# A change to a kernel

A Trainium2 kernel in Tile for eight cores. Each change is traced through the code before it is run; then its result is given, and at the end why.

## The inputs

From the reference program:

~~~python
D_MODEL = 2048
BATCH = 1
SEQ = 512
DEPTH = 1
HEAD_DIM = 64
A_Q_HEADS = 16
A_KV_HEADS = 4
A_GROUP = A_Q_HEADS // A_KV_HEADS
WINDOW = 128
B_HEADS = 16
BLOCK = 128
D_FF = ((8 * D_MODEL // 3 + 255) // 256) * 256
EPS = 1e-6
A_Q_W = A_Q_HEADS * HEAD_DIM
A_KV_W = A_KV_HEADS * HEAD_DIM
B_W = B_HEADS * HEAD_DIM
IN_SPLITS = (A_Q_W, A_KV_W, A_KV_W, B_W, B_W, B_W, D_MODEL, D_MODEL)
IN_WIDTH = sum(IN_SPLITS)
IN_OFFSETS = tuple(int(o) for o in np.cumsum(IN_SPLITS)[:-1])
kernel_name = "hybrid_swa_sink_stickbreaking_gated"
_drawn_inputs = setup_float32
def setup_float32(seed: int = 0) -> dict:
    key = jax.random.key(0)
    ks = jax.random.split(key, 12)
    f32 = jnp.float32
    def w(k, shape, fan_in):
        return jax.random.normal(k, shape, f32) * (fan_in ** -0.5)
    def gain(k, shape):
        return 1.0 + 0.02 * jax.random.normal(k, shape, f32)
    return {
        "x": jax.random.normal(ks[0], (BATCH, SEQ, D_MODEL), f32),
        "norm_mix_g": gain(ks[1], (DEPTH, D_MODEL)),
        "w_in": w(ks[2], (DEPTH, D_MODEL, IN_WIDTH), D_MODEL),
        "sink_logits": 0.5 * jax.random.normal(ks[3], (DEPTH, A_Q_HEADS), f32),
        "w_branch_a": w(ks[4], (DEPTH, A_Q_W, D_MODEL), A_Q_W),
        "w_branch_b": w(ks[5], (DEPTH, B_W, D_MODEL), B_W),
        "w_out": w(ks[6], (DEPTH, D_MODEL, D_MODEL), D_MODEL),
        "norm_ffn_g": gain(ks[7], (DEPTH, D_MODEL)),
        "w_ffn_in": w(ks[8], (DEPTH, D_MODEL, 2 * D_FF), D_MODEL),
        "w_ffn_down": w(ks[9], (DEPTH, D_FF, D_MODEL), D_FF),
        "norm_final_g": gain(ks[10], (D_MODEL,)),
    }
def setup_float32(seed=0):
    import zlib
    import numpy as np
    out = dict(_drawn_inputs(seed))
    spreads = {}
    factors = {'norm_mix_g': 5.139, 'sink_logits': 16.011, 'norm_ffn_g': 4.046, 'norm_final_g': 8.205}
    for name, (base, spread) in spreads.items():
        noise = np.random.default_rng([zlib.crc32(name.encode()), seed]).standard_normal(out[name].shape)
        drawn = base * np.exp(spread * noise) if base else spread * noise
        out[name] = __import__('jax').numpy.asarray(drawn.astype(out[name].dtype))
    for name, factor in factors.items():
        out[name] = (out[name] * factor).astype(out[name].dtype)
    return out
def setup_inputs():
    return {k: jnp.asarray(v).astype(jnp.bfloat16) for k, v in setup_float32(0).items()}
~~~

## The kernel

This version passes the check below.

~~~python
import numpy as np
from concourse import bass, mybir
BF = mybir.dt.bfloat16
F16 = mybir.dt.float16
F32 = mybir.dt.float32
ACTF = mybir.ActivationFunctionType
ALU = mybir.AluOpType
AX = mybir.AxisListType
PSUM = bass.MemoryType.PSUM
EIGHT = ("core_a", "core_b", "hbm")
D = 2048
KT = 16
S = 512
CH = 256
NEG = -1.0e30
EPS = 1e-6
def input_shard_spec():
    return {
        "x": (None, None, EIGHT),
        "norm_mix_g": (None, EIGHT),
        "sink_logits": (None, EIGHT),
        "w_branch_a": (None, None, EIGHT),
        "w_branch_b": (None, None, EIGHT),
        "w_out": (None, None, EIGHT),
        "norm_ffn_g": (None, EIGHT),
        "w_ffn_down": (None, None, EIGHT),
        "norm_final_g": (EIGHT,),
    }
def _bias_table():
    q = np.arange(128)[:, None]
    k = np.arange(256)[None, :]
    dist = 128 + q - k
    valid = (dist >= 0) & (dist < 128)
    tab = np.empty((8, 128, 2, 256), np.float32)
    for c in range(8):
        for h in range(2):
            slope = 2.0 ** (-8.0 * (2 * c + h + 1) / 16)
            tab[c, :, h, :] = np.where(valid, -slope * dist, NEG)
    return tab.reshape(8 * 128, 512)
def kernel(tc, ins, outs):
    nc = tc.nc
    out = outs[0]
    G = [list(range(8))]
    import contextlib
    es = contextlib.ExitStack()
    with es:
        P = lambda name, **kw: es.enter_context(tc.tile_pool(name=name, **kw))
        cst = P("cst", bufs=1)
        wts = P("wts", bufs=1)
        big = P("big", bufs=1)
        reg = P("reg", bufs=1)
        mgp = P("mgp", bufs=1)
        wk = P("wk", bufs=2)
        ps_mm = P("ps_mm", bufs=2, space=PSUM)
        ps_z = P("ps_z", bufs=4, space=PSUM)
        ps_pt = P("ps_pt", bufs=1, space=PSUM)
        ps_o = P("ps_o", bufs=1, space=PSUM)
        es.enter_context(tc.manual_schedule())
        def ld(dst, src):
            nc.sync.dma_start(out=dst, in_=src)
        xown = cst.tile([128, 4, 256], BF, name="xown")
        xr = ins["x"][0].rearrange("(t p) c -> p t c", p=128)
        for i in range(2):
            ld(xown[:, 2 * i:2 * i + 2, :], xr[:, 2 * i:2 * i + 2, :])
        gmb = cst.tile([128, 2], BF, name="gmb")
        nc.scalar.dma_start(out=gmb[:], in_=ins["norm_mix_g"][0].rearrange("(t p) -> p t", p=128))
        apid = nc.scalar.partition_id()
        ahalf = apid // 2
        pid = nc.sync.partition_id()
        half_pid = pid // 2
        nc.scalar.preload_act_table_set("natural_log_exp_and_others")
        identb = cst.tile([128, 128], BF, name="identb")
        nc.gpsimd.memset(identb[:], 0.0)
        nc.gpsimd.affine_select(
            out=identb[:], in_=identb[:], compare_op=ALU.not_equal, fill=1.0, base=0,
            pattern=[[-1, 128]], channel_multiplier=1,
        )
        ones = cst.tile([128, 128], BF, name="ones")
        nc.vector.memset(ones[:], 1.0)
        nones = cst.tile([128, 128], F16, name="nones")
        nc.vector.memset(nones[:], -1.0)
        mhalf = cst.tile([128, 4], F32, name="mhalf")
        nc.vector.memset(mhalf[:], -0.5)
        qp = {b: cst.tile([128, S], F16, name=f"qp{b}") for b in "AB"}
        vA = cst.tile([128, 4, 64], BF, name="vA")
        vB = cst.tile([128, 4, 128], BF, name="vB")
        w_in = ins["w_in"][0]
        def wcols(c0, n):
            return w_in[:, bass.ds(c0, n)].rearrange("(k p) c -> p k c", p=128)
        wq = {}
        for nm, o, n in (("qB", 0, 128), ("kB", 4096, 128), ("v", 8192, 192), ("qA", 14336, 128)):
            wq[nm] = reg.tile([128, KT, n], BF, name="w" + nm, offset=o)
        wg = [reg.tile([128, KT, 256], BF, name=f"wg{b}", offset=22528 + 8192 * b) for b in range(2)]
        def ghalf(pid_, t):
            return w_in[:, bass.ds(pid_ * 256 + 4608, 256)].rearrange("(r t p) c -> t p r c", t=2, p=128)[t]
        nc.scalar.dma_start(out=wg[0][:, 0:KT:2, :], in_=ghalf(apid, 0))
        def warm(n):
            wm = ps_o.tile([128, 512], F32, name="o")
            for _ in range(n):
                nc.tensor.matmul(
                    wm[:], lhsT=ones[:], rhs=ones[:].unsqueeze(1).broadcast_to([128, 4, 128]), start=True, stop=True
                )
        XS = 2.0 ** -6
        gms = cst.tile([128, 2], F32, name="gms")
        nc.vector.tensor_scalar_mul(gms[:], gmb[:], XS)
        hm = {(t, c): cst.tile([128, CH], F16, name=f"hm{t}{c}") for t, c in ((0, 0), (0, 1), (1, 1))}
        hms = cst.tile([128, CH // 2 + 4], F32, name="hm10")
        hm[1, 0] = hms[:, 0:CH // 2].bitcast(F16)
        ssx = hms[:, CH // 2:CH // 2 + 4]
        hT = {
            (t, c): reg.tile([128, 8, CH], F16, name=f"hT{t}{c}", offset=38912 + 8192 * t + 4096 * c)
            for t, c in ((0, 0), (0, 1), (1, 1))
        }
        hTs = cst.tile([128, 8, CH // 2 + 4], F32, name="hT10")
        hT[1, 0] = hTs[:, :, 0:CH // 2].bitcast(F16)
        ssxa = hTs[:, :, CH // 2:CH // 2 + 4]
        warm(4)
        xps = {}
        for c in range(2):
            for t in range(2):
                tp = ps_z.tile([128, CH], BF, name="z")
                for o in range(2):
                    nc.tensor.transpose(
                        tp[:, o * 128:(o + 1) * 128], xown[:, 2 * c + o, t * 128:(t + 1) * 128], identb[:]
                    )
                xps[t, c] = tp
                if t == 0:
                    nc.vector.tensor_scalar_mul(hm[0, c][:], tp[:], gms[:, 0:1])
                    if c == 1:
                        nc.vector.memset(wg[0][:, 1, 0:2], 0.0)
                elif c == 0:
                    nc.scalar.activation(hm[1, 0], tp[:], ACTF.Copy, scale=gms[:, 1:2])
        warm(8)
        xT = cst.tile([128, 2, S], BF, name="xT")
        junk = wts.tile([128, 4, 256], BF, name="jx", offset=16384)
        for i in range(4):
            if i < 2:
                nc.scalar.activation(junk[:, i, :], xown[:, i, :], ACTF.Square, accum_out=ssx[:, i:i + 1])
            else:
                nc.vector.scalar_tensor_tensor(
                    out=junk[:, i, :], in0=xown[:, i, :], scalar=1.0, in1=xown[:, i, :],
                    op0=ALU.mult, op1=ALU.mult, accum_out=ssx[:, i:i + 1],
                )
        for t, c in xps:
            if t and c:
                nc.scalar.activation(hm[1, 1][:], xps[1, 1][:], ACTF.Copy, scale=gms[:, 1:2])
            nc.scalar.copy(xT[:, t, c * CH:(c + 1) * CH], xps[t, c][:])
        def bcast(dst, src, pat):
            sm = sems.pop(0)
            inc = cc.remote_dma_broadcast_einops(dst, src, remote_sem=sm, repeat=pat)
            cc.wait_inc(sm, inc, acquire=[dst])
        def hold(tile_):
            nc.gpsimd.memset(tile_, 0.0)
        shared = [hT[0, 0][:], hT[0, 1][:], hTs[:], hT[1, 1][:]]
        with tc.collective(replica_groups=G, shared_outs=shared, sems=4) as cc:
            sems = list(cc.sems)
            bcast(hT[0, 0][:], hm[0, 0][:], "R p f -> S p R f")
            bcast(hT[0, 1][:], hm[0, 1][:], "R p f -> S p R f")
            bcast(hTs[:], hms[:], "R p f -> S p R f")
            hold(wg[0][:, 9, 0:2])
            bcast(hT[1, 1][:], hm[1, 1][:], "R p f -> S p R f")
            hold(wq["qA"][:, 0, 0:2])
        ntri = cst.tile([128, 128], F16, name="ntri")
        nc.gpsimd.affine_select(
            out=ntri[:], in_=nones[:], compare_op=ALU.is_ge, fill=0.0, base=0,
            pattern=[[-1, 128]], channel_multiplier=1,
        )
        maskB = cst.tile([128, 128], BF, name="maskB")
        nc.gpsimd.memset(maskB[:], 0.0)
        nc.gpsimd.affine_select(
            out=maskB[:], in_=maskB[:], compare_op=ALU.is_gt, fill=NEG, base=0,
            pattern=[[1, 128]], channel_multiplier=-1,
        )
        ident16 = cst.tile([128, 128], F16, name="ident16")
        nc.vector.tensor_copy(ident16[:], identb[:])
        def wcols_t(c0, n, t):
            return w_in[:, bass.ds(c0, n)].rearrange("(r t p) c -> t p r c", t=2, p=128)[t]
        for i in range(2):
            ld(wg[0][:, 8 * i + 1:8 * i + 8:2, :], ghalf(pid, 1)[:, 4 * i:4 * i + 4])
        for t in range(2):
            ld(wq["qA"][:, t::2, :], wcols_t(pid * 128, 128, t))
        ld(wq["v"][:, :, 0:64], wcols((pid % 2) * 256 + half_pid * 64 + 1024, 64))
        for t in range(2):
            ld(wq["v"][:, t::2, 64:192], wcols_t(pid * 128 + 3584, 128, t))
        ld(wq["qB"][:], wcols(pid * 128 + 1536, 128))
        ld(wq["kB"][:], wcols(pid * 128 + 2560, 128))
        bias = cst.tile([128, 2, 256], F32, name="bias")
        btab = nc.inline_tensor(_bias_table(), name="btab")
        ld(bias[:], btab[bass.ds(pid * 128, 128), :].rearrange("p (h k) -> p h k", h=2))
        sink = cst.tile([128, 2], BF, name="sink")
        ld(sink[:], ins["sink_logits"][0].partition_broadcast(128))
        gff = cst.tile([128, 2], BF, name="gff")
        ld(gff[:], ins["norm_ffn_g"][0].rearrange("(t p) -> p t", p=128))
        gfin = cst.tile([128, 256], BF, name="gfin")
        ld(gfin[:], ins["norm_final_g"][:].partition_broadcast(128))
        negsink = cst.tile([128, 2, 2], F32, name="negsink")
        sinkf = cst.tile([128, 2, 2], F32, name="sinkf")
        gfff = cst.tile([128, 2], F32, name="gfff")
        xTg = cst.tile([128, 2, S], F32, name="xTg")
        inv4 = cst.tile([128, 4], F32, name="inv4")
        epsx = cst.tile([128, 1], F32, name="epsx")
        nc.vector.memset(epsx[:], EPS * XS * XS)
        invx = cst.tile([128, S], F32, name="invx")
        def rms_x():
            ms = wk.tile([128, 4], F32, name="ms")
            nc.vector.tensor_reduce(out=ms[:], in_=ssxa.rearrange("p r o -> p o r"), axis=AX.X, op=ALU.add)
            nc.scalar.activation(inv4[:], ms[:], ACTF.Ln, scale=XS * XS / D, bias=epsx[:])
            nc.scalar.activation(inv4[:], inv4[:], ACTF.Exp, scale=-0.5)
            inv_split(inv4, invhl)
        invhl = cst.tile([128, 2, 4], BF, name="invhl")
        def inv_split(inv, hl):
            nc.vector.tensor_copy(hl[:, 0], inv[:])
            nc.vector.tensor_tensor(out=hl[:, 1], in0=inv[:], in1=hl[:, 0], op=ALU.subtract)
        def inv_spread(hl, ib):
            for o in range(hl.shape[2]):
                for m in range(2):
                    nc.tensor.matmul(
                        ib[:, o * 128:(o + 1) * 128], lhsT=hl[:, m, o:o + 1].broadcast_to([128, 128]), rhs=identb[:],
                        start=m == 0, stop=m == 1,
                    )
        def rms_spread():
            ib = ps_z.tile([128, S], F32, name="z")
            inv_spread(invhl, ib)
            nc.scalar.copy(invx[:], ib[:])
        kT = {b: cst.tile([128, S], F16, name=f"kT{b}") for b in "AB"}
        KS = [(t, r) for t in range(2) for r in range(8)]
        def mm_kb(acc, w, col, lo, hi):
            for n in range(lo, hi):
                t, r = KS[n]
                for c in range(2):
                    nc.tensor.matmul(
                        acc[:, c * CH:(c + 1) * CH], lhsT=w[:, 2 * r + t, col:col + 128], rhs=hT[t, c][:, r, :],
                        start=n == 0 and c == 0, stop=n == KT - 1 and c == 1,
                    )
                yield 0.262
        def q_evac(b, acc):
            nc.vector.scalar_tensor_tensor(
                out=qp[b][:], in0=acc[:], scalar=0.125, in1=invx[:], op0=ALU.mult, op1=ALU.mult,
            )
        def run(it):
            for _ in it:
                pass
        OTm = {(b, c): cst.tile([128, CH], BF, name=f"OTm{b}{c}") for b in "AB" for c in range(2)}
        OT = {}
        for i, (b, c) in enumerate(OTm):
            OT[b, c] = big.tile([128, 8, CH], BF, name=f"OT{b}{c}", offset=i * 4096)
        sg = [cst.tile([128, 4, CH], F16, name=f"sg{c}") for c in range(2)]
        def filler():
            for t in range(2):
                acc = ps_mm.tile([128, S], F32, name="mm")
                yield from mm_kb(acc, wg[1], t * 128, 0, 16)
                g_evac(1, t, acc)
        kvm = cst.tile([128, 4, 64], F16, name="kvm")
        kvall = big.tile([128, 8, 4, 64], F16, name="kvall", offset=0)
        kdup = cst.tile([128, 4, 128], F16, name="kdup")
        def project_v():
            for i0 in range(2):
                va = ps_mm.tile([128, 2, 192], F32, name="mm")
                for t in range(2):
                    for o in range(2):
                        for r in range(8):
                            nc.tensor.matmul(
                                va[:, o, :], lhsT=hT[t, i0][:, r, o * 128:(o + 1) * 128], rhs=wq["v"][:, 2 * r + t, :],
                                start=t == o == r == 0, stop=t == 1 and o == 1 and r == 7,
                            )
                for o in range(2):
                    i = 2 * i0 + o
                    nc.scalar.activation(kvm[:, i, :], va[:, o, 0:64], ACTF.Copy, scale=inv4[:, i:i + 1])
                for o in range(2):
                    i = 2 * i0 + o
                    nc.vector.tensor_scalar_mul(vB[:, i, :], va[:, o, 64:192], inv4[:, i:i + 1])
        def k_pick():
            for d in range(2):
                nc.scalar.copy(
                    kdup[:, :, 64 * d:64 * d + 64], kvall[:, bass.ds(ahalf * 2, 1), :, :].rearrange("p o i z -> p (o i) z")
                )
        def v_pick():
            nc.scalar.copy(vA[:], kvall[:, bass.ds(ahalf * 2 + 1, 1), :, :].rearrange("p o i z -> p (o i) z"))
        def kA_tr():
            tp = ps_pt.tile([128, 4, 128], F16, name="pt")
            for i in range(4):
                nc.tensor.transpose(tp[:, i, :], kdup[:, i, :], ident16[:])
            nc.scalar.copy(kT["A"][:], tp[:].rearrange("p i t -> p (i t)"))
        def g_evac(b, t, acc):
            for c in range(2):
                nc.vector.tensor_tensor(
                    out=sg[c][:, 2 * b + t, :], in0=acc[:, c * CH:(c + 1) * CH], in1=invx[:, c * CH:(c + 1) * CH],
                    op=ALU.mult,
                )
        FL = filler()
        spent = [0.0]
        def fill(us):
            end = spent[0] + us
            while spent[0] < end:
                v = next(FL, None)
                if v is None:
                    return
                spent[0] += v
        accg = [ps_mm.tile([128, S], F32, name="mm") for _ in range(2)]
        def mm_quarter(m, t, c, rs=range(8)):
            for r in rs:
                nc.tensor.matmul(
                    accg[m][:, c * CH:(c + 1) * CH], lhsT=wg[0][:, 2 * r + t, m * 128:(m + 1) * 128],
                    rhs=hT[t, c][:, r, :], start=t == 0 and c == 0 and r == 0, stop=t == 1 and c == 1 and r == 7,
                )
        for c in range(2):
            for m in range(2):
                mm_quarter(m, 0, c)
        for rs in (range(4), range(4, 8)):
            for m in range(2):
                mm_quarter(m, 1, 0, rs)
        rms_x()
        for m in range(2):
            mm_quarter(m, 1, 1)
        rms_spread()
        for m in range(2):
            g_evac(0, m, accg[m])
        acc = ps_z.tile([128, S], F32, name="z")
        run(mm_kb(acc, wq["qA"], 0, 0, 16))
        q_evac("A", acc)
        project_v()
        with tc.collective(replica_groups=G, shared_outs=[kvall[:]], sems=1, stream="kv") as cc:
            sems = list(cc.sems)
            bcast(kvall[:], kvm[:], "R p i z -> S p R i z")
            hold(wg[1][:, 0, 0:2])
        ld(wg[1][:], wcols(pid * 256 + 6656, 256))
        wbr = [reg.tile([128, 8, 256], BF, name=f"wbr{b}", offset=55296 + 4096 * b) for b in range(2)]
        ld(wbr[0][:], ins["w_branch_a"][0].rearrange("(k p) c -> p k c", p=128))
        ld(wbr[1][:], ins["w_branch_b"][0].rearrange("(k p) c -> p k c", p=128))
        wo = reg.tile([128, KT, 256], BF, name="wo", offset=63488)
        ld(wo[:], ins["w_out"][0].rearrange("(k p) c -> p k c", p=128))
        wfa = wts.tile([128, KT, 2, 256], BF, name="wfa", offset=0)
        wfb = wts.tile([128, KT, 896], BF, name="wfb", offset=16384)
        w_ff = ins["w_ffn_in"][0]
        def fcols(c0, n):
            return w_ff[:, bass.ds(c0, n)].rearrange("(k p) c -> p k c", p=128)
        for g in range(2):
            ld(wfa[:, :, g, :], fcols(pid * 704 + 5632 * g, 256))
        nc.vector.tensor_scalar_mul(negsink[:], sink[:].unsqueeze(1).broadcast_to([128, 2, 2]), -1.0)
        nc.vector.tensor_copy(sinkf[:], sink[:].unsqueeze(1).broadcast_to([128, 2, 2]))
        nc.vector.tensor_copy(gfff[:], gff[:])
        for t in range(2):
            nc.vector.tensor_scalar_mul(xTg[:, t, :], xT[:, t, :], gfff[:, t:t + 1])
        GR = [[3, 2], [1], [0]]
        units = [(h, g) for g in range(3) for h in range(2)]
        zt, segs_of, sp_of, a_of = {}, {}, {}, {}
        for u in units:
            segs, w = [], 0
            for kb in GR[u[1]]:
                segs.append((kb, w))
                w += S - 128 * kb
            segs_of[u] = (segs, w)
        Lt = {}
        def b_mask(*gs):
            for g in gs:
                for h in range(2):
                    zt[h, g] = ps_z.tile([128, S], F32, name="z")
                    for kb, o in segs_of[h, g][0]:
                        nc.tensor.matmul(
                            zt[h, g][:, o:o + 128], lhsT=identb[:], rhs=maskB[:], start=o == 0, stop=kb == GR[g][-1]
                        )
        def b_z(*gs):
            for g in gs:
                for kb, o in segs_of[0, g][0]:
                    for h in range(2):
                        hr = slice(64 * h, 64 * h + 64)
                        nc.tensor.matmul(
                            zt[h, g][:, o:o + S - 128 * kb], lhsT=kT["B"][hr, kb * 128:(kb + 1) * 128],
                            rhs=qp["B"][hr, kb * 128:S], start=False, stop=True, skip_group_check=True,
                        )
                for h in range(2):
                    u = h, g
                    n, w = units.index(u) % 4, segs_of[u][1]
                    Lt[u] = big.tile([128, S], F32, name=f"L{n}", offset=8192 + 2048 * n)
                    nc.vector.tensor_scalar_min(Lt[u][:, 0:w], zt[u][:, 0:w], 30.0)
        def b_log(*us):
            for u in us:
                L, w = Lt[u], segs_of[u][1]
                nc.scalar.activation(L[:, 0:w], L[:, 0:w], ACTF.Exp)
            for u in us:
                L, w = Lt[u], segs_of[u][1]
                nc.scalar.activation(L[:, 0:w], L[:, 0:w], ACTF.Ln, bias=1.0)
        def b_sp(u):
            h, g = u
            segs, w = segs_of[u]
            sp = mgp.tile([128, S], F16, name=f"sp{h}{g}", offset=1024 * (3 * h + g))
            nc.vector.tensor_tensor(out=sp[:, 0:w], in0=zt[u][:, 0:w], in1=Lt[u][:, 0:w], op=ALU.max)
            for kb, o in segs:
                sp_of[h, kb] = (sp, o)
        def b_back(u):
            h, g = u
            segs, w = segs_of[u]
            z = zt[u]
            for kb, o in segs:
                sp, so = sp_of[h, kb]
                n = S - 128 * kb
                later = [k2 for k2 in range(kb + 1, 4)]
                end = kb == segs[-1][0]
                nc.tensor.matmul(
                    z[:, o:o + n], lhsT=ntri[:], rhs=sp[:, so:so + n], start=False, stop=end and not later,
                    skip_group_check=True,
                )
                for k2 in later:
                    s2, o2 = sp_of[h, k2]
                    n2 = S - 128 * k2
                    nc.tensor.matmul(
                        z[:, o + n - n2:o + n], lhsT=nones[:], rhs=s2[:, o2:o2 + n2], start=False,
                        stop=end and k2 == 3, skip_group_check=True,
                    )
            a = mgp.tile([128, S], BF, name=f"a{h}{g}", offset=1024 * (6 + 3 * h + g))
            nc.scalar.activation(a[:, 0:w], z[:, 0:w], ACTF.Exp)
            for kb, o in segs:
                a_of[h, kb] = (a, o)
        def b_out():
            ob = ps_o.tile([128, S], F32, name="o")
            seq = sorted(a_of, key=lambda t: (t[1], t[0]))
            for n, (h, kb) in enumerate(seq):
                a, o = a_of[h, kb]
                nc.tensor.matmul(
                    ob[64 * h:64 * h + 64, kb * 128:S], lhsT=vB[:, kb, h * 64:h * 64 + 64], rhs=a[:, o:o + S - 128 * kb],
                    start=n < 2, stop=n >= len(seq) - 2,
                )
            for c in range(2):
                nc.vector.tensor_copy(OTm["B", c][:], ob[:, c * CH:(c + 1) * CH])
        ast = {}
        def a_score(pr):
            scs = [ps_z.tile([128, 2, 256], F32, name="z") for _ in range(2)]
            for o in range(2):
                i = 2 * pr + o
                ks = 128 if i == 0 else 0
                for h in range(2):
                    hr = slice(64 * h, 64 * h + 64)
                    nc.tensor.matmul(
                        scs[h][:, o, ks:256], lhsT=qp["A"][hr, i * 128:i * 128 + 128],
                        rhs=kT["A"][hr, 128 * (i - 1) + ks:128 * (i + 1)], start=True, stop=True,
                    )
            for o in range(2):
                i = 2 * pr + o
                ks = 128 if i == 0 else 0
                sb = reg.tile([128, 2, 256], F32, name=f"sb{i}", offset=22528 + 2048 * i)
                for h in range(2):
                    nc.vector.tensor_tensor_reduce(
                        sb[:, h, ks:256], scs[h][:, o, ks:256], bias[:, h, ks:256], scale=-1.0,
                        scalar=negsink[:, 0, h:h + 1], op0=ALU.add, op1=ALU.min, accum_out=nm4[pr][:, o, h:h + 1],
                    )
                ast[i] = [ks, sb]
        nm4 = [cst.tile([128, 2, 2], F32, name=f"nm4{pr}") for pr in range(2)]
        es4 = [cst.tile([128, 2, 2], F32, name=f"es4{pr}") for pr in range(2)]
        l4 = [cst.tile([128, 2, 2], F32, name=f"l4{pr}") for pr in range(2)]
        def a_exp(pr):
            nm, es_, l = nm4[pr], es4[pr], l4[pr]
            nc.vector.tensor_tensor(out=es_[:], in0=sinkf[:], in1=nm[:], op=ALU.add)
            for o in range(2):
                i = 2 * pr + o
                ks, sb = ast[i]
                p = reg.tile([128, 2, 256], F16, name=f"p{i}", offset=14336 + 1024 * i)
                for h in range(2):
                    nc.scalar.activation(
                        p[:, h, ks:256], sb[:, h, ks:256], ACTF.Exp, scale=-1.0, bias=nm[:, o, h:h + 1],
                        accum_out=l[:, o, h:h + 1]
                    )
                ast[i] = [ks, p]
            nc.scalar.activation(es_[:], es_[:], ACTF.Exp)
        def a_norm(pr):
            es_, l = es4[pr], l4[pr]
            nc.vector.tensor_tensor(out=l[:], in0=l[:], in1=es_[:], op=ALU.add)
            nc.vector.reciprocal(l[:], l[:])
            for o in range(2):
                i = 2 * pr + o
                dg = reg.tile([128, 2, 128], F16, name=f"dg{i}", offset=20480 + 512 * i)
                for h in range(2):
                    (nc.gpsimd if o else nc.vector).tensor_scalar_mul(dg[:, h, :], ident16[:], l[:, o, h:h + 1])
                ast[i].append(dg)
        def a_tr(i):
            ks, p, dg = ast[i]
            pt_ps = ps_pt.tile([128, 2, 2, 128], F32, name="pt")
            b0 = ks // 128
            for h in range(2):
                for kb in range(b0, 2):
                    nc.tensor.matmul(
                        pt_ps[:, h, kb, :], lhsT=p[:, h, kb * 128:(kb + 1) * 128], rhs=dg[:, h, :], start=True, stop=True
                    )
            pt = wk.tile([128, 2, 2, 128], BF, name="ptsb")
            nc.scalar.copy(pt[:, :, b0:2, :], pt_ps[:, :, b0:2, :])
            ast[i] = pt
        def a_out(c):
            oa = ps_o.tile([128, 2, 128], F32, name="o")
            seq = [(o, h, kb) for o in range(2) for kb in range(2) for h in range(2) if c or o or kb]
            for n, (o, h, kb) in enumerate(seq):
                i = 2 * c + o
                first = kb == 0 or i == 0
                nc.tensor.matmul(
                    oa[64 * h:64 * h + 64, o, :], lhsT=vA[:, i - 1 + kb, :], rhs=ast[i][:, h, kb, :],
                    start=first, stop=kb == 1,
                )
            nc.vector.tensor_copy(OTm["A", c][:], oa[:].rearrange("p o q -> p (o q)"))
        u = units
        MGm = [[cst.tile([128, CH], BF, name=f"MGm{c}{t}") for t in range(2)] for c in range(2)]
        MG = [[mgp.tile([128, 8, CH], BF, name=f"MG{c}{t}", offset=8192 * c + 4096 * t) for t in range(2)] for c in range(2)]
        accq = ps_o.tile([128, S], F32, name="o")
        run(mm_kb(accq, wq["qB"], 0, 0, 14))
        k_pick()
        kA_tr()
        v_pick()
        run(mm_kb(accq, wq["qB"], 0, 14, 16))
        acck = ps_mm.tile([128, S], F32, name="mm")
        run(mm_kb(acck, wq["kB"], 0, 0, 1))
        a_score(0)
        a_exp(0)
        a_score(1)
        a_exp(1)
        a_norm(0)
        q_evac("B", accq)
        run(mm_kb(acck, wq["kB"], 0, 1, 14))
        b_mask(0, 1)
        run(mm_kb(acck, wq["kB"], 0, 14, 16))
        a_tr(0)
        nc.vector.tensor_tensor(out=kT["B"][:], in0=acck[:], in1=invx[:], op=ALU.mult)
        a_norm(1)
        fill(1.0)
        a_tr(1)
        b_z(0, 1)
        b_log((0, 0), (1, 0))
        a_out(0)
        with tc.collective(replica_groups=G, shared_outs=[OT["A", c][:] for c in range(2)], sems=2, stream="otA") as cc:
            sems = list(cc.sems)
            bcast(OT["A", 0][:], OTm["A", 0][:], "R p f -> S p R f")
            fill(0.6)
            a_tr(2)
            b_sp(u[0])
            b_sp(u[1])
            fill(1.2)
            a_tr(3)
            b_log(u[2])
            fill(0.3)
            b_back(u[0])
            b_back(u[1])
            a_out(1)
            bcast(OT["A", 1][:], OTm["A", 1][:], "R p f -> S p R f")
            hold(wfb[:, 0, 0:2])
            ld(wfb[:, 0:8, 0:448], fcols(pid * 704 + 256, 448)[:, 0:8])
        b_log(u[3])
        b_sp(u[2])
        fill(0.8)
        b_mask(2)
        b_z(2)
        b_sp(u[3])
        b_log(u[4], u[5])
        fill(0.8)
        b_back(u[2])
        fill(0.3)
        b_back(u[3])
        b_sp(u[4])
        b_sp(u[5])
        fill(0.8)
        b_back(u[4])
        b_back(u[5])
        fill(0.5)
        b_out()
        with tc.collective(replica_groups=G, shared_outs=[OT["B", c][:] for c in range(2)], sems=2, stream="otB") as cc:
            sems = list(cc.sems)
            for c in range(2):
                bcast(OT["B", c][:], OTm["B", c][:], "R p f -> S p R f")
            fill(1000)
            for c in range(2):
                for t in range(2):
                    nc.scalar.activation(sg[c][:, t::2, :], sg[c][:, t::2, :], ACTF.Sigmoid)
        shared = [m[:] for mm in MG for m in mm]
        with tc.collective(replica_groups=G, shared_outs=shared, sems=4, stream="mg") as cc:
            sems = list(cc.sems)
            def br_mm(acc, c, t, bi):
                for r in range(8):
                    nc.tensor.matmul(
                        acc[:, bi, :], lhsT=wbr[bi][:, r, t * 128:(t + 1) * 128], rhs=OT["AB"[bi], c][:, r, :],
                        start=r == 0, stop=r == 7,
                    )
            def br_merge(acc, c, t):
                m1 = wk.tile([128, 2, CH], F32, name="m1")
                nc.vector.tensor_tensor(out=m1[:], in0=acc[:], in1=sg[c][:, t::2, :], op=ALU.mult)
                nc.vector.tensor_tensor(out=MGm[c][t][:], in0=m1[:, 0, :], in1=m1[:, 1, :], op=ALU.add)
                bcast(MG[c][t][:], MGm[c][t][:], "R p f -> S p R f")
            for c in range(2):
                accs = [ps_mm.tile([128, 2, CH], F32, name="mm") for _ in range(2)]
                if c == 0:
                    br_mm(accs[0], c, 0, 0)
                    br_mm(accs[1], c, 1, 0)
                for t in range(2):
                    if c:
                        br_mm(accs[t], c, t, 0)
                    br_mm(accs[t], c, t, 1)
                    br_merge(accs[t], c, t)
        H2m = [[cst.tile([128, CH], BF, name=f"H2m{c}{t}") for t in range(2)] for c in range(2)]
        H2 = [[big.tile([128, 8, CH], BF, name=f"H2{c}{t}", offset=c * 8192 + t * 4096) for t in range(2)] for c in range(2)]
        x2b = [cst.tile([128, 2, CH], BF, name=f"x2b{c}") for c in range(2)]
        ssm = [cst.tile([128, 2], F32, name=f"ssm{c}") for c in range(2)]
        ssa = [cst.tile([128, 8, 2], F32, name=f"ssa{c}") for c in range(2)]
        act = {
            (c, j): reg.tile([128, 8, CH], BF, name=f"act{c}{j}", offset=22528 + (6 * c + j) * 4096)
            for c in range(2) for j in range(6)
        }
        ym = [cst.tile([128, 256], BF, name=f"ym{t}") for t in range(4)]
        ssy = [cst.tile([128, 2], F32, name=f"ssy{t}") for t in range(4)]
        ssya = [cst.tile([128, 8, 2], F32, name=f"ssya{t}") for t in range(4)]
        HALVES = [[(0, 256)]] * 3 + [[(0, 192), (192, 256)]]
        epst = cst.tile([128, 1], F32, name="epst")
        nc.vector.memset(epst[:], EPS)
        ya = [mgp.tile([128, 8, 256], BF, name=f"ya{t}", offset=4096 * t) for t in range(4)]
        wd = reg.tile([128, 8, 5, 256], BF, name="wd", offset=0)
        wdh = reg.tile([128, 4, 256], BF, name="wdh", offset=20480)
        wdn = ins["w_ffn_down"][0]
        wdr = wdn.rearrange("(r f) c -> r f c", r=8)
        wdp = wdn.rearrange("(i o f) c -> o f i c", i=4, o=2)
        shared = [*(h[:] for hh in H2 for h in hh), ssa[0][:]]
        with tc.collective(replica_groups=G, shared_outs=shared, sems=5, stream="late") as cc:
            sems = list(cc.sems)
            sqs = {}
            def out_tile(c, t):
                acc = ps_mm.tile([128, CH], F32, name="mm")
                for n, (tk, r) in enumerate(KS):
                    nc.tensor.matmul(
                        acc[:], lhsT=wo[:, 2 * r + tk, t * 128:(t + 1) * 128], rhs=MG[c][tk][:, r, :],
                        start=n == 0, stop=n == KT - 1,
                    )
                xc = xT[:, t, c * CH:(c + 1) * CH]
                nc.vector.scalar_tensor_tensor(
                    out=H2m[c][t][:], in0=acc[:], scalar=gfff[:, t:t + 1], in1=xTg[:, t, c * CH:(c + 1) * CH],
                    op0=ALU.mult, op1=ALU.add,
                )
                x2 = wk.tile([128, CH], F32, name="gt")
                nc.vector.tensor_tensor(out=x2[:], in0=acc[:], in1=xc, op=ALU.add)
                if t == 0:
                    sqs[c] = wk.tile([128, 2, CH], BF, name="pb")
                nc.scalar.activation(sqs[c][:, t, :], x2[:], ACTF.Square)
                nc.scalar.copy(x2b[c][:, t, :], x2[:])
                bcast(H2[c][t][:], H2m[c][t][:], "R p f -> S p R f")
            def ss_part(c):
                sp_ = ps_pt.tile([128, 2], F32, name="pt")
                for o in range(2):
                    for t in range(2):
                        nc.tensor.matmul(
                            sp_[:, o:o + 1], lhsT=sqs[c][:, t, o * 128:(o + 1) * 128], rhs=ones[:, 0:1],
                            start=t == 0, stop=t == 1,
                        )
                nc.vector.tensor_copy(ssm[c][:], sp_[:])
                bcast(ssa[c][:], ssm[c][:], "R p o -> S p R o")
            out_tile(0, 0)
            out_tile(0, 1)
            out_tile(1, 0)
            ss_part(0)
            hold(wfb[:, 8, 0:896])
            ld(wfb[:, 8:16, 0:448], fcols(pid * 704 + 256, 448)[:, 8:16])
            ld(wfb[:, :, 512:896], fcols(pid * 704 + 5632 + 256, 384))
            ld(wfb[:, :, 448:512], fcols(pid * 704 + 5632 + 640, 64))
            out_tile(1, 1)
            nc.scalar.preload_act_table_set("silu_and_others")
        def ffw(j, g, k):
            if j < 2:
                return wfa[:, k, g, j * 128:(j + 1) * 128]
            c0 = 512 * g + (j - 2) * 128
            return wfb[:, k, c0:c0 + 128]
        hls = {}
        def inv_pre(c):
            ms = wk.tile([128, 2], F32, name="ms2")
            nc.vector.tensor_reduce(out=ms[:], in_=ssa[c][:].rearrange("p r o -> p o r"), axis=AX.X, op=ALU.add)
            nc.vector.tensor_scalar(out=ms[:], in0=ms[:], scalar1=1.0 / D, scalar2=EPS, op0=ALU.mult, op1=ALU.add)
            inv2 = wk.tile([128, 2], F32, name="inv2")
            nc.gpsimd.tensor_tensor(out=inv2[:], in0=ms[:], in1=mhalf[:, 0:2], op=ALU.pow)
            hls[c] = wk.tile([128, 2, 2], BF, name="hl")
            inv_split(inv2, hls[c])
        inv_pre(0)
        invb = {}
        def inv_bc(c):
            ib_ps = ps_z.tile([128, CH], F32, name="z")
            inv_spread(hls[c], ib_ps)
            invb[c] = wk.tile([128, CH], F32, name="invb")
            nc.scalar.copy(invb[c][:], ib_ps[:])
        def ffn_mm(c, j):
            if j == 5:
                acc = ps_z.tile([128, CH], F32, name="z")
                for n, (t, r) in enumerate(KS):
                    nc.tensor.matmul(
                        acc[:], lhsT=wfb[:, 2 * r + t, 384:512], rhs=H2[c][t][:, r, :],
                        start=n == 0, stop=n == KT - 1,
                    )
                return 64, acc[0:64], acc[64:128]
            acc = ps_z.tile([128, 2, CH], F32, name="z")
            for g in range(2):
                if g == 1 and c == j == 0:
                    ss_part(1)
                    inv_bc(0)
                for n, (t, r) in enumerate(KS):
                    nc.tensor.matmul(
                        acc[:, g, :], lhsT=ffw(j, g, 2 * r + t), rhs=H2[c][t][:, r, :],
                        start=n == 0, stop=n == KT - 1,
                    )
            return 128, acc[:, 0, :], acc[:, 1, :]
        def ffn_act(c, j, n, ga, ua):
            ia, iu = (invb[c][0:64], invb[c][64:128]) if j == 5 else (invb[c][:], invb[c][:])
            am = wk.tile([128, CH], BF, name=("am0", "am1", "ptsb")[j % 3])
            gt = wk.tile([128, CH], F32, name="gt")
            nc.vector.tensor_tensor(out=gt[0:n], in0=ga, in1=ia, op=ALU.mult)
            sl = wk.tile([128, CH], F32, name="sl")
            nc.scalar.activation(sl[0:n], gt[0:n], ACTF.Silu)
            ut = wk.tile([128, CH], F32, name="lb")
            nc.vector.tensor_tensor(out=ut[0:n], in0=ua, in1=iu, op=ALU.mult)
            nc.vector.tensor_tensor(out=am[0:n], in0=sl[0:n], in1=ut[0:n], op=ALU.mult)
            bcast(act[c, j][0:n], am[0:n], "R p f -> S p R f")
        for c in range(2):
            shared = [act[c, j][:] for j in range(6)] + ([ssa[1][:]] if c == 0 else [])
            with tc.collective(replica_groups=G, shared_outs=shared, sems=len(shared), stream=f"ff{c}") as cc:
                sems = list(cc.sems)
                for j in ((0, 1, 2, 3, 4, 5), (0, 1, 5, 2, 3, 4))[c]:
                    got = ffn_mm(c, j)
                    if c == 0 and j == 3:
                        inv_pre(1)
                    if c == 0 and j == 4:
                        inv_bc(1)
                    ffn_act(c, j, *got)
                    if c == 0 and j == 1:
                        hold(wd[:, 0, 0, 0:2])
                        for r in range(8):
                            ld(wd[:, r], wdr[r, 0:640, :].rearrange("(j p) c -> p j c", p=128))
                        ld(wdh[0:64], wdp[0, 640:704])
                        ld(wdh[64:128], wdp[1, 640:704])
                    if (c, j) == (0, 5) or (c, j) == (1, 2):
                        nc.vector.tensor_copy(act[c, 5][64:128, 0:8:2, :], act[c, 5][0:64, 1:8:2, :])
        inv3s, obs = {}, {}
        def down(tt):
            c, o = divmod(tt, 2)
            tok = slice(o * 128, (o + 1) * 128)
            hv = HALVES[tt]
            for n, (a, b) in enumerate(hv):
                y = ps_mm.tile([128, b - a], F32, name="mm")
                for t in range(2):
                    lo, hi = max(a, 128 * t), min(b, 128 * t + 128)
                    if lo < hi:
                        nc.tensor.matmul(
                            y[:, lo - a:hi - a], lhsT=x2b[c][:, t, tok], rhs=identb[:, lo - 128 * t:hi - 128 * t],
                            start=lo == a, stop=False,
                        )
                for i in range(4):
                    nc.tensor.matmul(
                        y[:], lhsT=act[c, 5][:, 2 * i, tok], rhs=wdh[:, i, a:b], start=False, stop=False
                    )
                for j in range(5):
                    for r in range(8):
                        nc.tensor.matmul(
                            y[:], lhsT=act[c, j][:, r, tok], rhs=wd[:, r, j, a:b], start=False,
                            stop=j == 4 and r == 7,
                        )
                jk = wk.tile([128, 256], BF, name="jk")
                nc.scalar.activation(jk[:, 0:b - a], y[:], ACTF.Square, accum_out=ssy[tt][:, n:n + 1])
                nc.vector.tensor_tensor(out=ym[tt][:, a:b], in0=y[:], in1=gfin[:, a:b], op=ALU.mult)
                if n == len(hv) - 1:
                    bcast(ssya[tt][:, :, 0:n + 1], ssy[tt][:, 0:n + 1], "R p f -> S p R f")
                bcast(ya[tt][:, :, a:b], ym[tt][:, a:b], "R p f -> S p R f")
        def norm(tt):
            n = len(HALVES[tt])
            ms = wk.tile([128, 1], F32, name="ms3")
            nc.vector.tensor_reduce(out=ms[:], in_=ssya[tt][:, :, 0:n], axis=AX.XY, op=ALU.add)
            inv3 = inv3s[tt] = wk.tile([128, 1], F32, name="inv3")
            nc.scalar.activation(inv3[:], ms[:], ACTF.Ln, scale=1.0 / D, bias=epst[:])
            nc.scalar.activation(inv3[:], inv3[:], ACTF.Exp, scale=-0.5)
        def store(tt):
            inv3 = inv3s[tt]
            ob = big.tile([128, D], BF, name=f"ob{tt}", offset=4096 * tt)
            src = ya[tt][:].rearrange("p r f -> p (r f)")
            dst = out[0, tt * 128:(tt + 1) * 128, :]
            for a, b in ((0, 640), (640, 1664)):
                nc.vector.tensor_scalar_mul(ob[:, a:b], src[:, a:b], inv3[:])
                if a == 0:
                    nc.scalar.activation(ob[:, 1664:D], src[:, 1664:D], ACTF.Copy, scale=inv3[:])
                    if tt != 2:
                        nc.scalar.dma_start(out=dst[:, 1664:D], in_=ob[:, 1664:D])
                if tt == 2 and a:
                    b = D
                nc.sync.dma_start(out=dst[:, a:b], in_=ob[:, a:b])
        shared = [*(y[:] for y in ya), *(s_[:] for s_ in ssya)]
        with tc.collective(replica_groups=G, shared_outs=shared, sems=9, stream="down") as cc:
            sems = list(cc.sems)
            nc.scalar.preload_act_table_set("natural_log_exp_and_others")
            for tt in range(4):
                down(tt)
                if tt:
                    store(tt - 1)
                norm(tt)
            store(3)
~~~

## The check

Each version is built for the chip and then run in the instruction-level simulator with its race detector on. The run must end, and the outputs must be finite and agree with the reference within bounds. A version can fail by a data race, a semaphore race, a deadlock, NaN or inf, wrong values, a read of memory that it has not written, or a refusal by the build. The simulator fills memory that was never written with NaN and refuses most reads of bytes that still belong to an earlier tile. Tile gives a tile its slot at its first write; tiles of one tag take their slots in the order in which the code first writes them, while other ready work may be reordered; a deadlock over slots is found when the kernel is built.

## Change 1, to the kernel above

~~~diff
--- before.py
+++ after.py
@@ -387,6 +387,19 @@
             nc.vector.tensor_tensor(out=sp[:, 0:w], in0=zt[u][:, 0:w], in1=Lt[u][:, 0:w], op=ALU.max)
             for kb, o in segs:
                 sp_of[h, kb] = (sp, o)
+                if kb == 3:
+                    suf[h, 3] = [(sp, o, 128)]
+        suf = {}
+        def b_suffix(h, kb):
+            e = nc.gpsimd if kb == 2 else nc.vector
+            sp, o = sp_of[h, kb]
+            sf = mgp.tile([128, 256], F16, name=f"sf{h}{kb}", offset=12288 + 512 * (2 * h + kb - 1))
+            for n, (s2, o2, w) in enumerate(suf[h, kb + 1]):
+                e.tensor_tensor(
+                    out=sf[:, 128 * n:128 * n + w], in0=sp[:, o + 128 * n + 128:o + 128 * n + 128 + w],
+                    in1=s2[:, o2:o2 + w], op=ALU.add,
+                )
+            suf[h, kb] = [(sp, o, 128), (sf, 0, S - 128 * kb - 128)]
         def b_back(u):
             h, g = u
             segs, w = segs_of[u]
@@ -394,19 +407,18 @@
             for kb, o in segs:
                 sp, so = sp_of[h, kb]
                 n = S - 128 * kb
-                later = [k2 for k2 in range(kb + 1, 4)]
                 end = kb == segs[-1][0]
                 nc.tensor.matmul(
-                    z[:, o:o + n], lhsT=ntri[:], rhs=sp[:, so:so + n], start=False, stop=end and not later,
+                    z[:, o:o + n], lhsT=ntri[:], rhs=sp[:, so:so + n], start=False, stop=end and kb == 3,
                     skip_group_check=True,
                 )
-                for k2 in later:
-                    s2, o2 = sp_of[h, k2]
-                    n2 = S - 128 * k2
-                    nc.tensor.matmul(
-                        z[:, o + n - n2:o + n], lhsT=nones[:], rhs=s2[:, o2:o2 + n2], start=False,
-                        stop=end and k2 == 3, skip_group_check=True,
-                    )
+                off = o + 128
+                for s2, o2, w in suf[h, kb + 1] if kb < 3 else ():
+                    nc.tensor.matmul(
+                        z[:, off:off + w], lhsT=nones[:], rhs=s2[:, o2:o2 + w], start=False,
+                        stop=end and off + w == o + n, skip_group_check=True,
+                    )
+                    off += w
             a = mgp.tile([128, S], BF, name=f"a{h}{g}", offset=1024 * (6 + 3 * h + g))
             nc.scalar.activation(a[:, 0:w], z[:, 0:w], ACTF.Exp)
             for kb, o in segs:
@@ -529,6 +541,8 @@
             a_tr(2)
             b_sp(u[0])
             b_sp(u[1])
+            for h in range(2):
+                b_suffix(h, 2)
             fill(1.2)
             a_tr(3)
             b_log(u[2])
@@ -550,6 +564,8 @@
         b_back(u[2])
         fill(0.3)
         b_back(u[3])
+        for h in range(2):
+            b_suffix(h, 1)
         b_sp(u[4])
         b_sp(u[5])
         fill(0.8)
@@ -759,8 +775,8 @@
             ms = wk.tile([128, 1], F32, name="ms3")
             nc.vector.tensor_reduce(out=ms[:], in_=ssya[tt][:, :, 0:n], axis=AX.XY, op=ALU.add)
             inv3 = inv3s[tt] = wk.tile([128, 1], F32, name="inv3")
-            nc.scalar.activation(inv3[:], ms[:], ACTF.Ln, scale=1.0 / D, bias=epst[:])
-            nc.scalar.activation(inv3[:], inv3[:], ACTF.Exp, scale=-0.5)
+            nc.scalar.activation(inv3[:], ms[:], ACTF.Sqrt, scale=1.0 / D, bias=epst[:])
+            nc.vector.reciprocal(inv3[:], inv3[:])
         def store(tt):
             inv3 = inv3s[tt]
             ob = big.tile([128, D], BF, name=f"ob{tt}", offset=4096 * tt)
@@ -778,7 +794,7 @@
         shared = [*(y[:] for y in ya), *(s_[:] for s_ in ssya)]
         with tc.collective(replica_groups=G, shared_outs=shared, sems=9, stream="down") as cc:
             sems = list(cc.sems)
-            nc.scalar.preload_act_table_set("natural_log_exp_and_others")
+            nc.scalar.preload_act_table_set("sqrt_and_others")
             for tt in range(4):
                 down(tt)
                 if tt:
~~~

### Trace

1. The diff, hunk by hunk.
   - `b_sp`: records `suf[h, 3] = [(sp, o, 128)]`.
   - New dict `suf` and function `b_suffix(h, kb)`. It creates F16 tiles `sf{h}{kb}` [128, 256] in `mgp` at 12288 + 512·(2h+kb−1), and adds on gpsimd (kb 2) or vector (kb 1).
   - `b_back`: the `later` loop over `nones` matmuls becomes a loop over `suf[h, kb + 1]` with a running `off`. It touches the `ps_z` bank of `zt[u]`.
   - Calls: `b_suffix(h, 2)` inside the otA collective after `b_sp(u[1])`, and `b_suffix(h, 1)` after `b_back(u[3])`.
   - `norm`: Ln and Exp become Sqrt plus a vector reciprocal on `inv3`.
   - The "down" preload becomes `sqrt_and_others`.

2. Layout of the segments. `GR = [[3, 2], [1], [0]]` gives for g=0 the segs (3,0),(2,128) with w = 128+256 = 384. For g=1 it gives (1,0) with w = 384, and for g=2 (0,0) with w = 512. So `sp_of[h,3] = (sp,0)`, `sp_of[h,2] = (sp,128)` and `suf[h,3] = [(sp,0,128)]`. `suf` is assigned before any call of `b_sp`, so the name resolves.

3. Does `b_suffix(h, 2)` add matching queries? With o=128, n=0, w=128, the output is sf[0:128] = sp[256:384] + sp[0:128]. Block 2 holds queries 256..511 in columns 128..384, so columns 256..384 are queries 384..511. Block 3 holds the same queries in columns 0..128. They match, and `suf[h,2] = [(sp,128,128),(sf,0,128)]`.

4. `b_suffix(h, 1)` has o=0 in the g=1 tile. For n=0, sf[0:128] = sp1[128:256] + sp0[128:256], which is queries 256..383. For n=1, sf[128:256] = sp1[256:384] + sf2[0:128], which is queries 384..511. Then `suf[h,1] = [(sp1,0,128),(sf1,0,256)]`, and 256 columns fill the tile exactly.

5. Are these bytes free and legal? The `a` tiles end at 1024·(6+5)+1024 = 12288. The sf tiles take 12288..14336, 512 bytes each, with no overlap among the four. `MG[1][1]` at 12288..16384 now covers them. The last reader of sf is `b_back(u[4])` or `b_back(u[5])`. `MG` is filled in the "mg" collective, written later, which declares the tile in `shared_outs`. MG[1][0] over the `a` bytes has the same form: an earlier local tile whose release must precede the shared write. Tile's tracking covers that release.
   gpsimd reads and writes only SBUF F16 here. The Trainium skill's PSUM page bars GpSimd from PSUM, and no operand is in PSUM.

6. Could the gpsimd adds between the two `bcast` calls of otA hang? They wait for `sp`, which comes from `zt` and `Lt`, that is from TensorE, ScalarE and VectorE work already written in `b_z` and `b_log`. None of those reads `OT["A", c]`. The second broadcast waits behind the adds, but the adds do not wait for it, so there is no cycle.

7. `b_back` column check. For kb=2: off = 128+128 = 256, z[256:384] with sp[0:128], stop since 384 = o+n = 128+256. For kb=1: z[128:256] with sp0[128:256], then z[256:384] with sf2[0:128]. For kb=0: z[128:256] with sp1[0:128], then z[256:512] with sf1[0:256], stop at 512. The sums equal the removed per-block matmuls up to F16 rounding of the suffix.

8. What does the new loop do to the other locals of `b_back`? The function begins `segs, w = segs_of[u]`. The new loop is `for s2, o2, w in suf[h, kb + 1] if kb < 3 else ():`, so it rebinds `w`. The removed loop bound only `k2`, `s2`, `o2`, `n2`. After the loops come `a = mgp.tile([128, S], BF, ...)` and `nc.scalar.activation(a[:, 0:w], z[:, 0:w], ACTF.Exp)`. Which `w` is read there?
   - u[0], u[1] (g=0): kb=3 takes the empty tuple and w stays 384. kb=2 sets w = 128. The Exp writes a[:, 0:128] rather than 0:384.
   - u[2], u[3] (g=1): the last tuple is (sf,0,128), so w = 128 rather than 384.
   - u[4], u[5] (g=2): the last tuple is (sf,0,256), so w = 256 rather than 512.

9. Who reads the missing columns? `a_of[h, kb] = (a, o)` still uses the full layout. `b_out` sorts by kb: h=0 and h=1 at kb=0 first, with `rhs=a[:, o:o + S - 128 * kb]` = a[:, 0:512] of the g=2 tile. Columns 256..512 have no writer under that name. Then kb=1 reads a[:, 0:384] with 128..384 missing, and kb=2 reads a[:, 128:384], entirely missing. Only kb=3 reads written columns.

10. What do those bytes hold? The `a` tiles lie at 6144..12288 of `mgp`. The earlier writers in that pool are `sp` (0..6144) and `sf` (12288..14336). `MG` and `ya` are written later. So the bytes belong to no earlier tile and were never written: a NaN fill, not another tile's data that would be refused. The first matmul of `b_out` multiplies NaN columns into `ob[..., 256:512]`, and the kb=2 matmuls hit the same queries. The copy to `OTm["B", 1]` carries NaN into the broadcast, the branch product and the output. It happens on every core and every schedule.

11. The tail. `inv3` = sqrt(ms/D + EPS), then the vector reciprocal: the same quantity as exp(−0.5·ln(·)). The ScalarE page advises VectorE's reciprocal together with Sqrt. ScalarE in this phase also runs Square and Copy, which that page's filler remark suggests are in the set; the page says a load is put before every activation that needs one, so a missing function would cost a load. `inv3` is rewritten in place on vector and its readers are ordered by Tile. Closed.

12. Weighing. The suffix algebra, tile bytes, gpsimd placement and Sqrt tail all hold. The fault is the rebound `w` in `b_back`: each `a` tile gets its Exp on only 128 or 256 columns, while `b_out` reads all of them. The cause is a read of never-written SBUF. Since such bytes are filled with NaN and belong to no earlier tile, the forecast is that it shows itself as NaN from the first matmul of `b_out` onwards, with a report as an unwritten read the nearest alternative.

Verdict before the run: it produces NaN or inf (chance of passing: 2 in 100).

### Result

The version read memory that it had not written, or went out of bounds.

~~~text
concourse.bass_interp.WorkerFailure: Worker process crashed during simulation: 1 (exit code 1), 2 (exit code 1), 4 (exit code 1), 5 (exit code 1), 7 (exit code 1), 8 (exit code 1)
Worker 1 raised RuntimeError: Attempt to read data for sbuf tensor a02_839 (id: 119) accessed memory that's partially uninitialized
(The other workers' errors are in this exception's `raised`, and on stderr.)
~~~

## Trying a fix

Step 8 found this fault. The message's a02_839 is likely tile a02, so h=0, g=2: w should be 512, but the loop header `for s2, o2, w in suf[h, kb + 1]` leaves 256, and `b_out` reads a[:, 0:512]. The Exp needs the segment width back, so the loop variable takes another name.

~~~diff
--- before.py
+++ after.py
@@ -414,10 +414,10 @@
                 )
                 off = o + 128
-                for s2, o2, w in suf[h, kb + 1] if kb < 3 else ():
-                    nc.tensor.matmul(
-                        z[:, off:off + w], lhsT=nones[:], rhs=s2[:, o2:o2 + w], start=False,
-                        stop=end and off + w == o + n, skip_group_check=True,
-                    )
-                    off += w
+                for s2, o2, n2 in suf[h, kb + 1] if kb < 3 else ():
+                    nc.tensor.matmul(
+                        z[:, off:off + n2], lhsT=nones[:], rhs=s2[:, o2:o2 + n2], start=False,
+                        stop=end and off + n2 == o + n, skip_group_check=True,
+                    )
+                    off += n2
             a = mgp.tile([128, S], BF, name=f"a{h}{g}", offset=1024 * (6 + 3 * h + g))
             nc.scalar.activation(a[:, 0:w], z[:, 0:w], ACTF.Exp)
~~~

With `n2` in the loop, `w` stays 384, 384 and 512, so each Exp writes every column that `b_out` reads. `b_suffix` also binds `w`, but reads it only inside its loop. What remains is what the first fault could hide: the F16 rounding of the suffix sums, the sf bytes reused by MG[1][1], and the Sqrt tail. The column sums match the removed matmuls, so these weigh little. Chance of passing: 88 in 100.

The patched version passed the check.

The run confirms that with the loop width renamed `n2` the check passes; the patched version was not run on a chip. The patch cures the fault: each Exp again covers the full segment width of its tile. It adds no order and gives up no part of the change. The suffix adds, the `sf` tiles and the Sqrt tail passed together, and none was tested alone.

## Why change 1 failed

A Python loop target is a local of the whole function, so a loop that unpacks into `w` replaces the `w` that later lines read. The rule comes from the language of the code. Before the change, the inner loop of `b_back` bound only `k2`, `s2`, `o2` and `n2`, which left the width intact. A chip would be harmed too (not run): by the code, attention weights would come from whatever those SBUF bytes held.

The trace in hindsight. The cause was found, but the way it would show itself was not. Steps 8 and 9 decided the case, and their widths recount correctly.

Step 10 is false in "The copy to `OTm["B", 1]` carries NaN into the broadcast": the run ends with a RuntimeError at a read, before that copy. Its "The first matmul of `b_out` multiplies NaN columns into `ob[..., 256:512]`" is false for the same reason: the read was refused. Step 12 is false in "it shows itself as NaN from the first matmul of `b_out` onwards": the report of an unwritten read, which that step named second, is what came.

The patched version keeps the suffix adds, the `sf` tiles and the Sqrt tail, so the questions of steps 3 to 7 and 11 are settled as far as the simulator goes.

To carry over. When a rewritten loop unpacks tuples inside a function, compare each loop target with the locals used after the loop, and recount the written width against the width that later reads take. In this check a matmul operand with never-written columns was refused at the read, not passed on as NaN.
